# A change to a kernel

A Trainium2 kernel in Tile. Each change is traced through the code before it is run; then its result is given, and at the end why.

## The inputs

From the reference program:

~~~python
D_MODEL = 1024
BATCH = 1
SEQ = 512
DEPTH = 2
N_MEM = 256
NORM_EPS = 1e-6
NEG_INF = -1e30
ATTN_BLOCK = 128
LRU_WIDTH = 1024
LRU_BLOCKS = 16
LRU_BLOCK_DIM = LRU_WIDTH // LRU_BLOCKS
CONV_WIDTH = 4
LRU_C = 8.0
LRU_A_MIN = 0.9
LRU_A_MAX = 0.999
DIL_GROUPS = ((128, 1), (512, 4), (2048, 16))
DIL_HEADS = 4
DIL_HEAD_DIM = 128
DIL_WIDTH = DIL_HEADS * DIL_HEAD_DIM
DIL_QKV = len(DIL_GROUPS) * DIL_WIDTH
MEM_HEADS = 4
MEM_HEAD_DIM = 64
MEM_WIDTH = MEM_HEADS * MEM_HEAD_DIM
NSA_HEADS = 16
NSA_KV_GROUPS = 2
NSA_HEADS_PER_GROUP = NSA_HEADS // NSA_KV_GROUPS
NSA_HEAD_DIM = 64
NSA_WIDTH = NSA_HEADS * NSA_HEAD_DIM
NSA_KV = NSA_KV_GROUPS * NSA_HEAD_DIM
CMP_BLOCK = 32
CMP_STRIDE = 16
SLC_BLOCK = 64
SLC_TOP_N = 8
WIN_SIZE = 512
PHI_HIDDEN = 256
SEL_FORCE = 1e6
N_EVEN = (DEPTH + 1) // 2
N_ODD = DEPTH // 2
HAWK_IN_SPLITS = (LRU_WIDTH, LRU_WIDTH, DIL_QKV, DIL_QKV, DIL_QKV, DIL_WIDTH, MEM_WIDTH, MEM_WIDTH)
HAWK_IN = sum(HAWK_IN_SPLITS)
MEM_LEN = 256
def setup_inputs(seed=0):
    out = dict(first_inputs(seed))
    for name, value in second_inputs(seed + 1).items():
        if name != "x":
            out[name + "_2"] = value
    return out
def setup_inputs(seed=0):
    import zlib
    import numpy as np
    out = dict(_drawn_inputs(seed))
    spreads = {}
    factors = {'hawk_norm': 5.693,
     'hawk_gate_a_b': 8.0,
     'hawk_gate_x_b': 8.0,
     'hawk_mem_norm': 8.0,
     'nsa_norm': 7.273,
     'nsa_pe_k': 8.0,
     'nsa_pe_v': 2.949,
     'nsa_mem_norm': 8.0,
     'mem_2': 3.609,
     'lambda_q1_2': 4.649,
     'lambda_k1_2': 4.924,
     'lambda_q2_2': 8.0,
     'lambda_k2_2': 6.804,
     'diff_subln_g_2': 38.924,
     'w_mem_kv_2': 3.529,
     'w_br_mem_2': 3.528,
     'router_bias_2': 6.895}
    for name, (base, spread) in spreads.items():
        noise = np.random.default_rng([zlib.crc32(name.encode()), seed]).standard_normal(out[name].shape)
        drawn = base * np.exp(spread * noise) if base else spread * noise
        out[name] = __import__('jax').numpy.asarray(drawn.astype(out[name].dtype))
    for name, factor in factors.items():
        out[name] = (out[name] * factor).astype(out[name].dtype)
    return out
~~~

## The kernel

This version passes the check below. Parts that the changes do not touch are left out, as marked.

~~~python
import math
from contextlib import ExitStack, contextmanager, nullcontext
import concourse.bass as bass
import concourse.tile as tile
from concourse import mybir
from concourse.masks import make_identity
F32 = mybir.dt.float32
F32R = mybir.dt.float32r
BF16 = mybir.dt.bfloat16
I32 = mybir.dt.int32
AF = mybir.ActivationFunctionType
OP = mybir.AluOpType
# ... lines 13 to 15 left out
P = 128
T = 512
D = 1024
# ... lines 19 to 36 left out
T2 = (26, 29, 45, 26)
def slopes(n):
    return [float(2.0 ** (-8.0 * (i + 1) / n)) for i in range(n)]
class K:
    def __init__(self, tc, I, es):
        self.tc, self.nc, self.I = tc, tc.nc, I
        pool = lambda name, bufs=1, **kw: es.enter_context(tc.tile_pool(name=name, bufs=bufs, **kw))
        self.cp = pool("const")
        self.wp = pool("work")
        self.dp = pool("dram", space=DRAM)
        self.n = self.m = 0
# ... lines 48 to 54 stand in the diff
        with pool("e") as self.eh, pool("") as self.ph, pool("p", space=PSUM) as self.pp:
            yield
        self.eh, self.ph, self.pp, self.bufs = old
    def t2(self, dt=F32, name="t"):
# ... lines 59 to 66 stand in the diff
    def x2(self):
        return [self.t2(F32, "x") for _ in range(2)]
    def keep(self, shape, dt=F32, name="k"):
        return self.wp.tile([P] + list(shape), dt, name=name, tag=name, bufs=1)
    def small(self, shape, dt=F32, name="s", bufs=3):
        return self.ph.tile([P] + list(shape), dt, name=name, tag=name, bufs=bufs)
    def pj(self, name="pj"):
        return self.pp.tile([P, 512], F32, name=name, tag="pj", bufs=self.bufs["pj"])
    def ps(self, name="ps"):
        return self.pp.tile([P, 512], F32, name=name, tag="ps", bufs=self.bufs["ps"])
    def pt(self, name="pt"):
        return self.pp.tile([P, 512], F32, name=name, tag="pt", bufs=self.bufs["pt"])
    def po(self, name="po"):
        return self.pp.tile([P, 512], F32, name=name, tag="po", bufs=self.bufs["po"])
# ... lines 81 to 89 left out
    def after(self, marks):
        with self.tc.issue_after(marks[0].ins), self.tc.issue_after(marks[1].ins):
            yield
# ... lines 93 to 105 left out
    def behind(self):
        if self.last:
            self.last[1] -= 1
            with self.tc.issue_after(self.last[0].ins):
                yield self.nc.scalar
            if not self.last[1]:
                self.last = None
        else:
            yield self.nc.sync
    def chunk(self, pieces, kt=4):
        raw = self.wp.tile([P, 4, 256], F32, name="wr", tag="wr", bufs=4)
        wh = self.wp.tile([P, 4, 256], F32R, name="wh", tag="wh", bufs=3)
        wl = self.wp.tile([P, 4, 256], F32R, name="wl", tag="wl", bufs=3)
        c = 0
        eng = self.nc.gpsimd if self.last else self.nc.vector
# ... lines 121 to 125 left out
        with self.after(self.hold) if self.hold else nullcontext():
# ... lines 127 to 141 left out
    def mm3(self, ps, a, b, first, last):
        mm = self.nc.tensor.matmul
        mm(ps, a[0], b[0], start=first, stop=False)
        mm(ps, a[0], b[1], start=False, stop=False)
        mm(ps, a[1], b[0], start=False, stop=last)
    def fm(self, w, x, n=512, cols=2):
        for j in range(cols):
            ps = self.pj()
# ... lines 150 to 152 left out
            yield ps
# ... lines 154 to 167 left out
    def rsqrt(self, y, v, n):
# ... lines 169 to 174 left out
        for _ in range(3):
# ... lines 176 to 181 left out
    def rms(self, xs, q=None, eps=1e-6):
        nc = self.nc
        n = len(xs)
        s = self.small([4, 2], name="rms")
        q = q or self.t2(F32, "sq")
        for a, x in enumerate(xs):
            for h in range(2):
                sq = nc.scalar.activation(q, x[h], AF.Square, accum_out=s[:, h, a:a + 1])
        nc.vector.tensor_tensor(s[:, 2, :n], s[:, 0, :n], s[:, 1, :n], op=OP.add)
        nc.vector.tensor_scalar(s[:, 2, :n], s[:, 2, :n], 1.0 / D, eps, op0=OP.mult, op1=OP.add)
        self.rsqrt(s[:, 3, :n], s[:, 2, :n], n)
        d = self.small([2, P], name="diag", bufs=2)
        for a in range(n):
            dg = nc.vector.tensor_scalar(d[:, a], self.ident, s[:, 3, a:a + 1], None, op0=OP.mult)
        self.rms_end = [sq, dg]
        return s[:, 3], d
# ... lines 198 to 202 left out
    def features(self, xs, i0, out, g=None, b=None, diag=None):
        nc = self.nc
        c = slice(i0 * P, (i0 + 2) * P)
        for k in range(0, 8, 2):
            ps = self.pt()
            for u in range(2):
                f = (k + u) % 4 * P
                for a in range(2):
                    self.turn(ps[:, (2 * u + a) * P:(2 * u + a + 1) * P], xs[a][k // 4][:, f:f + P], diag and diag[a])
            for u in range(2):
                if len(out) < 8:
                    out.append(self.xt())
                h, l = [v[:, c] for v in out[k + u]]
                src = ps[:, u * 256:(u + 1) * 256]
                gk = 1.0 if g is None else g[:, k + u:k + u + 1]
                if b is not None:
                    t = self.t2(F32, "xb")[:, :256]
                    if u:
                        nc.vector.tensor_scalar(t, src, gk, b[:, k + u:k + u + 1], op0=OP.mult, op1=OP.add)
                    else:
                        nc.scalar.activation(t, src, AF.Identity, scale=gk, bias=b[:, k + u:k + u + 1])
                    self.hi(h, t)
                    self.lo(l, t, h)
                else:
                    self.hi(h, src, gk)
                    self.lo(l, src, h, gk)
# ... lines 229 to 233 left out
    def constants(self):
        nc, I, cp = self.nc, self.I, self.cp
        self.ident = cp.tile([P, P], F32, name="ident")
# ... lines 237 to 244 left out
        self.vec = {}
# ... lines 246 to 259 left out
        for r, src, n in srcs:
# ... lines 261 to 263 left out
            dst = cp.tile([P, n], F32, name=f"vec{len(self.vec)}")
            ps = self.pt()
            nc.tensor.transpose(ps[:, :n], src[:n], self.ident[:n, :n])
            nc.vector.tensor_copy(dst[:, :n], ps[:, :n])
            c = 0
            for name, a, m in r:
                self.vec[name, a // 8] = dst[:, c:c + m]
                c += m
            if r is rows[0]:
                yield
    def distances(self, causal):
        nc = self.nc
        t = self.ph.tile([P, 896], F32, name="pd")
# ... lines 277 to 285 left out
    def mem_x(self, name, gain, halves=None, pair=None):
        nc = self.nc
        def own():
            t = self.t2(F32R, "mx")
            return t[:, :256], t[:, 256:]
        pair = pair or own
        xs = []
        for i in range(2):
# ... lines 294 to 296 left out
            xs.append(m)
        diag = [None, None]
        if gain is not None:
            if self.mem_diag is None:
                self.mem_diag = self.ph.tile([P, 2, P], F32, name="memd")
                self.nc.gpsimd.tensor_copy(self.mem_diag, self.rms(xs, halves and halves()[0])[1])
            diag = [self.mem_diag[:, i] for i in range(2)]
        out = []
        for k in range(8):
# ... lines 306 to 308 left out
            h, l = pair()
# ... lines 310 to 312 left out
            out.append((h, l))
        return out
    def mem_kv(self, x, W, hd):
        nc = self.nc
        kw = 4 * hd
        khs, kls = [], []
        for c in range(0, kw, 256):
# ... lines 320 to 322 left out
            for j, ps in enumerate(self.fm(w, x, n=256)):
                if hd == 128:
# ... lines 325 to 333 left out
            if hd == 128:
                khs += h
                kls += l
        vs = [self.mk("mv") for _ in range(2)]
        for c in range(0, kw, 256):
            w = self.wcols(W, kw + c)
            ps = self.pj()
# ... lines 341 to 351 left out
    def qstack(self, ps, scale, n=512):
        out = []
        for a in range(2):
# ... lines 355 to 357 left out
            sc = scale[a] if isinstance(scale, list) else scale
            self.hi(hh, src, sc)
            self.lo(q[(1 - a) * 64:(2 - a) * 64, :n], src, hh, sc)
            out.append(q)
# ... lines 362 to 372 left out
    def softmax_neg(self, e, ps, bias, m, l, scale=1.0):
        nc = self.nc
        nc.vector.tensor_tensor_reduce(out=e, in0=ps, in1=bias, scale=scale, scalar=3e38, op0=OP.add, op1=OP.min,
                                       accum_out=m)
        nc.scalar.activation(e, e, AF.Exp, scale=-1.0, bias=m, accum_out=l)
# ... lines 378 to 384 stand in the diff
            for a in range(2):
                self.scores(ps[:, a * 256:(a + 1) * 256], q, kh[h], kl[h], i + a, 256)
            nc.vector.tensor_reduce(s[:, i:i + 2], ps.rearrange("p (a k) -> p a k", a=2), axis=AX.X, op=OP.max,
# ... lines 388 to 396 left out
        for j in range(2):
            pt = self.pt()
            for i in range(4):
                nc.tensor.transpose(pt[:, i * P:(i + 1) * P], e[:, i * 256 + j * P:i * 256 + (j + 1) * P], self.ident)
            t = self.t2(F32, "pT")
            nc.scalar.copy(t, pt)
            pts.append(t)
        for j in range(2):
            nc.tensor.matmul(po, vs[j][:, h * hd:(h + 1) * hd], pts[j], start=j == 0, stop=j == 1)
    def silu2(self, ps, n=512):
        nc = self.nc
        t = self.t2(F32, "sz")[:, :n]
        nc.scalar.activation(t, ps, AF.Tanh, scale=0.5)
        nc.vector.scalar_tensor_tensor(t, t, 1.0, ps, op0=OP.add, op1=OP.mult)
        return t
    def out_proj(self, y, W, k0, xs):
        nc = self.nc
        for c in range(0, D, 256):
            w = self.wcols(W, c, k0=k0, kt=len(y))
            for i in range(0, 4, 2):
                ps = self.pj()
# ... lines 418 to 421 left out
    def out_pairs(self, y, W, k0, xs, scale, after, each=None):
        nc = self.nc
        side = iter(())
        late = []
        for i in range(0, 4, 2):
            for c in range(0, D, 256):
                w = self.wcols(W, c, k0=k0, kt=len(y))
                ps = self.pj()
# ... lines 430 to 433 left out
                for step in late:
                    next(step, None)
                if each:
                    late = late[-1:] + [each(i, c)]
                next(side, None)
            if i:
                for _ in range(2):
                    for step in late:
                        next(step, None)
            side = after(i)
# ... lines 444 to 447 left out
    def dilated_masks(self):
        nc, cp = self.nc, self.ph
# ... lines 450 to 465 left out
    def hawk(self, x, after, prep, masks, rest):
        nc, I = self.nc, self.I
# ... lines 468 to 474 left out
        self.hold = None
        with self.after(start):
            mx = self.mem_x("mem", self.vec["hawk_mem_norm", 0], *prep)
        with self.after(end):
            for _ in rest:
                pass
# ... lines 481 to 483 left out
        kv = self.mem_kv(mx, I["hawk_w_mem_kv"][0], 64)
        yb += self.dilated(W, x, 1, sl, nscale, *masks)
        last = self.last_pe
        yb += self.mem_branch(x, W, 7168, kv, 64, 0.125)
        xs = [self.load_x(I["x"][0], i) for i in range(4)]
# ... lines 489 to 491 left out
        for name in ("hawk_gate_a_w", "hawk_gate_x_w"):
            t = self.et("gw")[:, :D].rearrange("p (c j) -> p c j", c=8)
# ... lines 494 to 497 left out
            gw.append(t)
        cw, cb = self.vec["hawk_conv_w", 0], self.vec["hawk_conv_b", 0]
        hb = self.ph.tile([P, 8], F32, name="hb")
        nc.vector.tensor_scalar(hb, self.vec["hawk_gate_x_b", 0], 0.5, None, op0=OP.mult)
        ya = []
        for c4 in range(0, 8, 2):
# ... lines 504 to 537 left out
            for c in range(c4, c4 + 2):
# ... lines 539 to 545 left out
                sz = self.silu2(pz)
                nc.vector.tensor_tensor(sz, sz, u, op=OP.mult)
                ya.append(self.split(sz, 0.5))
        mx = self.mem_x("mem", self.vec["nsa_mem_norm", 0], *prep)
        for _ in self.out_pairs(ya, I["hawk_w_out"][0], 0, xs, 1.0, lambda i: after(xs, i)):
            pass
        return mx
    def dilated(self, W, x, sp, sl, nscale, dx, d1, d2):
        nc = self.nc
        st = [self.small([4, 2, 2], name=f"st{g}") for g in range(3)]
        es = [[None] * 2 for _ in range(3)]
        for g in range(3):
            w = self.wcols(W, 2048 + g * 512 + sp * 256)
            qs, ks = [], []
# ... lines 560 to 576 left out
            for a in range(2):
                slope = sl[g * 4 + sp * 2 + a]
                bt = self.ph.tile([P, 384], F32, name="bt", tag="bt", bufs=2)
                if g == 0:
                    nc.scalar.activation(bt, dx, AF.Copy, scale=slope)
                    e = self.et("de")
                    for h in range(2):
                        ps = self.ps()
                        for b in range(2):
                            i = 2 * h + b
                            k0 = max(i - 1, 0) * P
                            nc.tensor.matmul(ps[:, b * 256:(b + 1) * 256], qs[a][:, i * P:(i + 1) * P],
# ... lines 589 to 594 left out
                else:
# ... lines 596 to 598 left out
                    for f in range(4):
                        o = slice(f * P, (f + 1) * P)
                        nc.tensor.matmul(ps[:, o], qs[a][:, o], ks[a][:, o], start=True, stop=True)
# ... lines 602 to 604 left out
                es[g][a] = e
# ... lines 606 to 610 left out
        for order in range(2):
# ... lines 612 to 628 left out
            wt.append(w)
        vt = []
        for g in range(3):
            v = [self.t2(F32, "dv").rearrange("p (i c) -> p i c", i=2) for _ in range(2)]
            w = self.wcols(W, 5120 + g * 512 + sp * 256)
            for i in range(0, 4, 2):
                ps = self.pj()
# ... lines 636 to 639 left out
            vt.append(v)
        zw = self.fm(self.wcols(W, 6656 + sp * 256), x)
        yb = []
        for a in range(2):
            pts = {}
            for g in range(3):
                n = 256 if g == 0 else P
                for i in range(4):
                    e = es[g][a][:, i * n:(i + 1) * n]
                    nc.vector.tensor_scalar(e, e, wt[min(g, 1)][:, i, g, a:a + 1], None, op0=OP.mult)
                for part in ((0, 1) if g == 0 else (0,)):
                    pt = self.pt()
                    for i in range(part, 4):
                        c = i * n + (P if (g == 0 and part == 0 and i) else 0)
                        nc.tensor.transpose(pt[:, i * P:(i + 1) * P], es[g][a][:, c:c + P], self.ident)
# ... lines 655 to 657 left out
            po = self.po()
            first = True
            for g in range(3):
                for i in range(4):
                    dst = po[:, i * P:(i + 1) * P] if g == 0 else po.rearrange("p (j f) -> p f j", f=4)[:, i]
                    for part in ((0, 1) if g == 0 and i else (0,)):
                        self.last_pe = nc.tensor.matmul(
                            dst, vt[g][(i - part) // 2][:, (i - part) % 2, a * P:(a + 1) * P], pts[g, part][:, i * P:(i + 1) * P],
                            start=first, stop=g == 2 and i == 3, skip_group_check=True)
                        first = False
            sz = self.silu2(next(zw))
            nc.vector.tensor_tensor(sz, sz, po, op=OP.mult)
            yb.append(self.split(sz, 0.5))
        return yb
    def mem_branch(self, x, W, c0, kv, hd, scale):
        nc = self.nc
        qs = []
        for ps in self.fm(self.wcols(W, c0), x):
            qs += self.qstack(ps, scale)
        zw = self.fm(self.wcols(W, c0 + 256), x)
        y = []
        for a in range(2):
            po = self.po()
            for b in range(2):
                self.mem_attn(qs[2 * a + b], kv, 64, 2 * a + b, po[b * 64:(b + 1) * 64], b)
            sz = self.silu2(next(zw))
            nc.vector.tensor_tensor(sz, sz, po, op=OP.mult)
            y.append(self.split(sz, 0.5))
        return y
    def compress_in(self, psk, psv):
        nc, I = self.nc, self.I
        X = []
        for name, ps in (("nsa_pe_k", psk), ("nsa_pe_v", psv)):
            xt = self.et("cx")[:, :D].rearrange("p (m g n) -> p m g n", m=16, g=2)
            nc.vector.memset(xt[:, :, :, 31:32], 0.0)
            pe = self.vec[name, 0]
# ... lines 694 to 696 left out
                                  ap=[list(ps[g * 64:(g + 1) * 64].ap[0]), [2, 16], [16, 31]])
                    nc.vector.tensor_tensor(xt[l * 64:(l + 1) * 64, :, g, :31], src,
                                            pe[l * 64:(l + 1) * 64, :, None].to_broadcast([64, 16, 31]), op=OP.add)
            X.append(xt)
        return X
    def compress(self, X, out):
        nc, I = self.nc, self.I
        ph = self.pj()
        w1 = {}
        for c in range(4):
            for b, name in enumerate(("nsa_phi_k_w1", "nsa_phi_v_w1")):
                raw = self.wp.tile([P, 4, 256], F32, name="wr", tag="wr", bufs=4)
                nc.sync.dma_start(raw, I[name][0][c * 512:(c + 1) * 512].rearrange("(k p) c -> p k c", p=P))
                w1[b] = raw
            for k in range(4):
                m = 4 * c + k
                for b in range(2):
                    nc.tensor.matmul(ph[b * 64:(b + 1) * 64, :256], X[b][:, m].rearrange("p g n -> p (g n)"),
                                     w1[b][:, k], start=m == 0, stop=m == 15)
            yield
        h = self.silu2(ph[:, :256], 256)
        pt = self.pt()
        for k in range(2):
            nc.tensor.transpose(pt[:, k * P:(k + 1) * P], h[:, k * P:(k + 1) * P], self.ident)
# ... lines 721 to 733 left out
        vm = []
        for g in range(2):
            v = self.small([2, 64], name=f"vm{g}")
# ... lines 737 to 739 left out
            vm.append(v)
        out.extend((pk, vm))
    def nsa(self, x, src, kv, after, prep):
        nc, I, cp = self.nc, self.I, self.ph
# ... lines 744 to 750 left out
        ksh = [self.ph.tile([P, 544], F32R, name="ksh", tag="xa", bufs=4) for _ in range(2)]
        ksl = [self.ph.tile([P, 544], F32R, name="ksl", tag="xa", bufs=4) for _ in range(2)]
        kwh = [self.rt("kwh", F32R) for _ in range(2)]
        kwl = [self.rt("kwl", F32R) for _ in range(2)]
        w = self.wcols([(W, 1280, 128), (W, 1536, 128)], 0)
        for b, ps in enumerate(self.fm(w, x)):
# ... lines 757 to 761 left out
        vt = [self.rt("nv").rearrange("p (a c) -> p a c", a=2) for _ in range(2)]
        for i in range(0, 4, 2):
            ps = self.pj()
            self.tm2(w, x, [lambda u, b=b: u[:, (i + b) * P:(i + b + 1) * P] for b in range(2)], ps)
            nc.scalar.copy(vt[i // 2], ps.rearrange("p (a c) -> p a c", a=2))
        G = cp.tile([P, 4, 48], F32, name="G")
        ps = next(self.fm(self.wcols(W, 1792, 128), x, cols=1))
        gl = self.t2(F32, "gl")
        nc.vector.tensor_copy(gl[:48], ps[:48])
        pt = self.pt()
        for i in range(4):
            nc.tensor.transpose(pt[:, i * 48:(i + 1) * 48], gl[:48, i * P:(i + 1) * P], self.ident[:48, :48])
# ... lines 774 to 783 left out
        next(steps)
        for _ in self.nsa_proj(x, W, 0, sl, side):
            next(steps, None)
        for _ in steps:
            pass
        pk, vm = cmp
        for g in range(2):
# ... lines 791 to 809 stand in the diff
        xs = [self.load_x(src, i) for i in range(4)]
        for _ in self.out_pairs(y, I["nsa_w_out"][0], 0, xs, 1.0, lambda i: after(xs, i)):
            pass
        return mx
    def nsa_proj(self, x, W, c, sl, out):
        qs, sz = [], []
        for j, ps in enumerate(self.fm(self.wcols(W, c * 256), x)):
            qs += self.qstack(ps, [-0.125 / sl[c * 4 + 2 * j + a] for a in range(2)])
            yield
        for ps in self.fm(self.wcols(W, 1840 + c * 256), x):
            sz.append(self.silu2(ps))
# ... lines 821 to 838 stand in the diff
            ps = self.ps()
            lo = 32 if i == 3 else 0
            m = max(256, 32 + n - lo)
            self.scores(ps[:, :m], q, ksh[g][:, lo:], ksl[g][:, lo:], i, m)
            self.softmax_neg(es[0][:, off[i]:off[i] + n], ps[:, 32 - lo:32 - lo + n], pd[:, b0:b0 + n],
# ... lines 844 to 851 left out
            self.softmax_neg(es[1][:, off[i]:off[i] + n], ps[:, :n], pd[:, b0:b0 + n],
# ... lines 853 to 857 left out
        for br in range(2):
            for i in range(4):
                e = es[br][:, off[i]:off[i] + (i + 1) * P]
                nc.vector.tensor_scalar(e, e, st[:, 1, br, i:i + 1], None, op0=OP.mult)
        if b:
            m = self.small([2, 4, 2], name="cm")
            nc.vector.tensor_reduce(m[:, 0], scv, axis=AX.X, op=OP.min)
            nc.vector.tensor_tensor(scv, scv, m[:, 0, :, :, None].to_broadcast([P, 4, 2, 32]), op=OP.subtract)
            for u in range(2):
                nc.scalar.activation(scv[:, :, u], scv[:, :, u], AF.Exp, scale=-sl[h - 1 + u])
            nc.vector.tensor_reduce(m[:, 1], scv, axis=AX.X, op=OP.add)
# ... lines 869 to 913 stand in the diff
        pos = p.tile([P, 4], I32, name="pos")
        nc.sync.dma_start(pos, self.I["positions_2"][0].rearrange("(i p) -> p i", p=P))
        tmp = self.rt("rc")
# ... lines 917 to 924 left out
        for which, quarter in ((0, 0.25), (2, 0.0)):
            r = trig[:, which]
# ... lines 927 to 973 left out
    def diff_proj(self, x, W, c, out):
        nc = self.nc
        def tok(w, ip):
            ps = self.pj()
# ... lines 978 to 981 left out
        for ip in range(2):
            t = [self.t2(F32, "kr") for _ in range(2)]
            self.rope(tok(w, ip), ip, t)
            kr += t
            yield
        w = self.wcols(W, c * 256)
        for ip in range(2):
            t = self.t2(F32, "qr")
            self.rope(tok(w, ip), ip, [t])
            qr.append(t)
            if ip == 0:
                ks = []
                for hh in range(4):
                    pt = self.pt()
                    for i in range(4):
                        nc.tensor.transpose(pt[:, i * P:(i + 1) * P], kr[i][:, hh * P:(hh + 1) * P], self.ident)
                    ks.append(self.split(pt, 1.0, "k"))
            yield
        w = self.wcols(W, 2048 + c * 256)
        vt, qs = [], []
        for ip in range(2):
# ... lines 1003 to 1005 left out
            vt.append(v.rearrange("p (b c) -> p b c", b=2))
            if ip == 0:
                for pair in range(2):
                    pt = self.pt()
                    for i in range(4):
                        nc.tensor.transpose(pt[:, i * P:(i + 1) * P],
                                            qr[i // 2][:, (i % 2) * 256 + pair * P:(i % 2) * 256 + (pair + 1) * P], self.ident)
                    qs += self.qstack(pt, -0.125)
            else:
                out.append((qs, ks, vt))
            yield
    def diff_head(self, l, b, qkv, gs, ya):
        nc = self.nc
        off = (0, 128, 384, 768)
        qs, ks, vt = qkv
        st = self.small([2, 2, 4], name="dst")
        es = [self.et("be") for _ in range(2)]
        for i in range(4):
            n = (i + 1) * P
            m = max(256, n)
            for u in range(2):
                ps = self.ps()
                kh, kl = ks[2 * b + u]
                self.scores(ps[:, :m], qs[2 * b + u], kh, kl, i, m)
                self.softmax_neg(es[u][:, off[i]:off[i] + n], ps[:, :n], self.cm[:, 384 - i * P:384 - i * P + n],
# ... lines 1031 to 1039 left out
        po = self.po()
        late = []
        for grp in ((0,), (1, 3), (2,), ()):
# ... lines 1043 to 1053 left out
            late = [(j, i, t[:, o * P:(o + 1) * P]) for o, (j, i) in enumerate(pairs)]
        ss = self.small([2, 4], name="ss")
        on = self.t2(F32, "on")
# ... lines 1057 to 1064 left out
        yield
        pt = self.pt()
        for i in range(4):
            nc.tensor.transpose(pt[:, i * P:(i + 1) * P], on[:, i * P:(i + 1) * P], self.ident)
        t = self.t2(F32, "yt")
        self.hi(t, pt, gs)
        ya.append(t)
    def diff_attn(self, l, x, W, fill):
        gs = self.small([1], name="gs", bufs=1)
        self.nc.vector.tensor_scalar(gs, self.vec["diff_subln_g_2", 0][:, l:l + 1], 1.0 - self.lam_init[l], None, op0=OP.mult)
        ya, qkv = [], []
        for _ in self.diff_proj(x, W, 0, qkv):
            pass
        for c in range(4):
            side = self.diff_proj(x, W, c + 1, qkv) if c < 3 else fill
            heads = [self.diff_head(l, b, qkv[c], gs, ya) for b in range(2)]
            for step in ORDER:
                if step < 2:
                    next(heads[step], None)
                else:
                    next(side, None)
        return ya
    def conv_branch(self, l, x, W):
        nc = self.nc
        cw = self.vec["conv_w_2", 0][:, l * 12:(l + 1) * 12]
        y = []
        for c in range(2):
            us = []
            for ps in self.fm(self.wcols(W, 4096 + c * 256), x):
                u = self.t2(F32, "cu")
                nc.scalar.copy(u, ps)
                us.append(u)
            vs = []
            for j, ps in enumerate(self.fm(self.wcols(W, 3584 + c * 256), x)):
                z = self.et("cz")[:, :544]
# ... lines 1100 to 1107 left out
                vs.append(v)
            for j, ps in enumerate(self.fm(self.wcols(W, 3072 + c * 256), x)):
                nc.vector.tensor_tensor(vs[j], vs[j], ps, op=OP.mult)
                y.append(self.split(vs[j]))
        return y
    def mem_branch2(self, kv, x, W):
        y = []
        for c in range(2):
            qs = [self.split(ps, float(128 ** -0.5), "q") for ps in self.fm(self.wcols(W, 4608 + c * 256), x)]
            for a in range(2):
                po = self.po()
                self.mem_attn(qs[a], kv, 128, 2 * c + a, po, 0)
                y.append(self.split(po))
        return y
    def gated(self, y, wb, gates, m):
        nc = self.nc
        for c in range(4):
            ts = gates(c)
            for j, ps in enumerate(self.fm(self.wcols(wb, c * 256, kt=len(y)), y)):
                t = ts[j]
                nc.vector.scalar_tensor_tensor(t, t, 1.0, ps, op0=OP.add, op1=OP.mult)
                if len(m) <= 2 * c + j:
                    m.append(t)
                else:
                    nc.vector.tensor_tensor(m[2 * c + j], m[2 * c + j], t, op=OP.add)
    def gates(self, b, c, x, W, ts):
        for ps in self.fm(self.wcols(W, 5120 + b * D + c * 256), x):
            t = self.t2(F32, "gt")
            self.nc.scalar.activation(t, ps, AF.Tanh, scale=0.5)
            ts.append(t)
            yield ts
    def gate_fill(self, x, W, ts):
        for c in range(4):
            yield from self.gates(0, c, x, W, ts)
# ... lines 1142 to 1171 left out
    def bcast(self, ap, l=0, q=None):
        ts, q = [], q or self.nc.sync
        for h in range(2):
            t = self.t2(F32, "bc")
            q.dma_start(t, bass.AP(tensor=ap.tensor, offset=ap.offset + l * D + h * 512, ap=[[0, P], [1, 512]]))
            ts.append(t)
        return ts
    def block(self, l, x, src, kv, finish):
        nc, I = self.nc, self.I
# ... lines 1181 to 1187 stand in the diff
            ya = self.diff_attn(l, x, W, fill)
            for _ in fill:
                pass
            yc = self.conv_branch(l, x, W)
# ... lines 1192 to 1202 left out
            if l == 0:
                mx = self.mem_x("mem_2", None, lambda: halves(self.et("mld")[:, :D]))
            sc = self.keep([4, 16], name="rsc")
            side = self.out_pairs(mg, I["w_out_2"][l], 0, xs, ALPHA, lambda i: self.after_mix(l, xs, i, gb, pl, sc, x1),
                           lambda i, c: self.logits(l, xs, pl, i, c))
            next(side)
            next(side)
            rt = self.route(sc)
            for _ in side:
                pass
            kv = self.mem_kv(mx, I["w_mem_kv_2"][1], 128) if l == 0 else None
        with self.phase(f"moe{l}", t2=T2[3], pj=5, ps=0, pt=3, po=0):
            st = [(f, i, self.ln_stats(f[i:i + 2], 1e-5 / ALPHA ** 2)) for i, f in self.moe(l, x1, rt)]
            with self.tc.issue_after(self.last[0].ins):
                gb = [self.bcast(I[n], l, nc.scalar) for n in ("ln2_g_2", "ln2_b_2")]
            for f, i, s in st:
                finish(f, i, s, gb, vec("ln2_g_2"), vec("ln2_b_2"))
        return kv
    def after_mix(self, l, xs, i0, gb, pl, sc, x1):
# ... lines 1222 to 1229 left out
        yield
        c = slice(i0, i0 + 2)
        tt(sc[:, c], pl[:, i0 * 16:(i0 + 2) * 16].rearrange("p (i e) -> p i e", i=2), bc(st[:, 1]), op=OP.mult)
        tt(sc[:, c], sc[:, c], u, op=OP.add)
        yield
        late = i0 > 0
        for a in range(2):
# ... lines 1237 to 1239 left out
            for v in range(2):
                eng = AFFINE[late][a][v]
                with self.tc.issue_after(self.ranked.ins) if late else nullcontext():
                    getattr(nc, eng[0]).tensor_tensor(t[v], x[v], gb[0][v], op=OP.mult)
                    getattr(nc, eng[1]).tensor_tensor(t[v], t[v], gb[1][v], op=OP.add)
            h, lo = [self.wp.tile([P, D], F32R, name="x1", tag="xt", bufs=8) for _ in range(2)]
            x1[i0 + a] = h, lo
            for v in range(2):
                o = slice(v * 512, (v + 1) * 512)
                self.hi(h[:, o], t[v])
                with self.tc.issue_after(self.routed.ins) if late else nullcontext():
                    self.lo(lo[:, o], t[v], h[:, o])
    def moe_constants(self):
# ... lines 1253 to 1276 left out
        for l in range(2):
            for j, name in enumerate(("ln1_g_2", "ln1_b_2")):
                v = self.vec[name, 0][:, l * 8:(l + 1) * 8, None].to_broadcast([P, 8, 16])
# ... lines 1280 to 1295 left out
    def first_max(self, v, oh, t, mx):
        nc = self.nc
        bc = lambda u: u[:, :, None].to_broadcast([P, 4, 16])
        nc.vector.tensor_reduce(mx, v, axis=AX.X, op=OP.max)
        nc.vector.tensor_tensor(t, v, bc(mx), op=OP.is_equal)
# ... lines 1301 to 1306 left out
        pt = self.pt()
# ... lines 1308 to 1383 left out
        tt(a, oh2, sc, op=OP.mult)
# ... lines 1385 to 1393 left out
        slot = self.small([4, 2], I32, name="rslot", bufs=1)
# ... lines 1395 to 1404 left out
                raw = self.wp.tile([P, 2, 512], F32, name="wr", tag="wr", bufs=4)
# ... lines 1406 to 1416 left out
                wh = self.wp.tile([P, 2, 512], F32R, name="wh", tag="wh", bufs=3)
# ... lines 1418 to 1425 left out
    def f4(self, dt=F32R, name="f4"):
        return self.ph.tile([P, D], dt, name=name, tag="f4", bufs=6)
# ... lines 1428 to 1455 left out
        pt = self.pt()
# ... lines 1457 to 1468 left out
    def moe(self, l, xs, rt):
        nc, I, tc = self.nc, self.I, self.tc
        oh1, oh2, sc, slotf, rank, ovi = rt
# ... lines 1472 to 1494 left out
        for e in range(16):
# ... lines 1496 to 1505 left out
            if e == 13:
                after = self.last_pe
# ... lines 1508 to 1519 left out
        pt = self.pt()
# ... lines 1521 to 1536 left out
        for i in range(4):
            for j in range(2):
                g = self.eh.tile([P, D], F32, name="yg", tag="mr", bufs=RAW[0]) if j else self.f4(F32, "yg")
                nc.gpsimd.indirect_dma_start(out=g, out_offset=None, in_=self.yd,
                                             in_offset=bass.IndirectOffsetOnAxis(ap=slot[:, i, j:j + 1], axis=0))
                gs.append(g)
# ... lines 1543 to 1549 left out
        def combine(p, h):
            for i in range(p, p + 2):
                ps = self.pj()
# ... lines 1553 to 1559 left out
        for c in range(2):
            py = self.pj()
# ... lines 1562 to 1571 left out
            last = nc.scalar.activation(h, py, AF.Identity, bias=0.0, scale=ws)
            self.lo(lo, py, h, ws)
            y.append((h, lo))
        self.last = [last, 4]
        combine(0, 1)
        yield 0, f
# ... lines 1578 to 1582 left out
        self.last = [last, 4]
        yield 2, f
    def softplus_neg(self):
        nc = self.nc
        lam = self.vec["hawk_lambda", 0]
        s = self.ph.tile([P, 5, 8], F32, name="sp")
# ... lines 1589 to 1604 left out
def body(tc, I, out, stop=None):
    with ExitStack() as es:
        k = K(tc, I, es)
        nc = k.nc
        mid = [k.dp.tile([T, D], F32, name=f"mid{i}") for i in range(3)]
        vec = lambda name: k.vec[name, 0]
        def feed(xs, x, gain, i):
            r, d = k.rms(xs[i:i + 2])
            yield r
            k.features(xs[i:i + 2], i, x, gain, None, [d[:, 0], d[:, 1]])
            yield r
        def after_hawk(x):
            def after(xs, i):
                for a in range(2):
                    k.put(out[0] if stop == "hawk" else mid[0], i + a, xs[i + a])
                return feed(xs, x, vec("nsa_norm"), i)
            return after
        def after_nsa(x):
            def after(xs, i):
                if stop in ("nsa", "nsa1"):
                    for a in range(2):
                        k.put(out[0], i + a, xs[i + a])
                    return
                for r in feed(xs, x, vec("final_norm"), i):
                    yield
                for a in range(2):
                    t = xs[i + a]
                    for h in range(2):
                        nc.vector.scalar_tensor_tensor(t[h], t[h], r[:, a:a + 1], fg[h], op0=OP.mult, op1=OP.mult)
                    k.put(mid[1], i + a, t)
            return after
        def between(x):
            def after(f, i, st, gb, g, b):
                for a in range(2):
                    k.normal(f[i + a], st, a, True)
                k.features(f[i:i + 2], i, x, g, b)
                for a in range(2):
                    k.affine(f[i + a], f[i + a], gb, nc.gpsimd, nc.gpsimd)
                    k.put(out[0] if stop == "ln1" else mid[2], i + a, f[i + a])
            return after
# ... lines 1645 to 1650 left out
                else:
                    k.normal_affine(t, t, st, a, gb)
                k.put(out[0], i + a, t)
        src = mid[0]
# ... lines 1655 to 1661 stand in the diff
                    pass
                k.moe_constants()
                k.rope_tables()
                if stop == "first1":
                    k.clear_slots()
                for i in range(0, 4, 2):
                    d = k.rms(xs[i:i + 2])[1]
                    k.features(xs[i:i + 2], i, x, vec("nsa_norm") if stop == "nsa1" else None, None,
                               [d[:, 0], d[:, 1]] if stop == "nsa1" else None)
                if stop == "nsa1":
                    kv = k.mem_kv(k.mem_x("mem", vec("nsa_mem_norm")), I["nsa_w_mem_kv"][0], 64)
# ... lines 1673 to 1687 stand in the diff
                    t = k.rt("mx", F32R)
                    return t[:, :256], t[:, 256:]
                mx = k.hawk(x, after_hawk(x2), (half, pair), masks, rest)
                if stop == "hawk":
                    return
                kv = k.mem_kv(mx, I["nsa_w_mem_kv"][0], 64)
                x = x2
# ... lines 1695 to 1701 stand in the diff
                held = []
                def pair():
                    if not held:
                        t = k.et("mx", F32R)
                        held.extend([t[:, 512:1024], t[:, :512]])
                    t = held.pop()
                    return t[:, :256], t[:, 256:]
                mx = k.nsa(x, src, kv, after_nsa(x2), lambda: k.mem_x("mem_2", None, half, pair))
                if stop in ("nsa", "nsa1"):
                    return
                kv = k.mem_kv(mx, I["w_mem_kv_2"][0], 128)
# ... lines 1713 to 1726 left out
    arrays, I = {}, {}
# ... lines 1728 to 1730 left out
        I[name] = nc.dram_tensor("in_" + name, a.shape, mybir.dt.from_np(a.dtype), kind="ExternalInput").ap()
# ... lines 1732 to 1736 left out
~~~

## The check

Each version is built for the chip and then run in the instruction-level simulator with its race detector on. The run must end, and the outputs must be finite and agree with the reference within bounds. A version can fail by a data race, a semaphore race, a deadlock, NaN or inf, wrong values, a read of memory that it has not written, or a refusal by the build. The simulator fills memory that was never written with NaN and refuses most reads of bytes that still belong to an earlier tile. Tile gives a tile its slot at its first write; tiles of one tag take their slots in the order in which the code first writes them, while other ready work may be reordered; a deadlock over slots is found when the kernel is built.

## Change 1, to the kernel above

~~~diff
--- before.py
+++ after.py
@@ -48,7 +48,7 @@
         self.split_end, self.hold = [None, None], None
         self.later, self.last, self.mem_diag = [], None, None
     @contextmanager
-    def phase(self, name, t2, e=0, r=0, pj=3, ps=2, pt=2, po=1):
+    def phase(self, name, t2, e=(), r=0, pj=3, ps=2, pt=2, po=1):
         old = [getattr(self, a, None) for a in ("eh", "ph", "pp", "bufs")]
         self.bufs = {"t2": t2, "e": e, "r": r, "pj": pj, "ps": ps, "pt": pt, "po": po}
         pool = lambda n, **kw: self.tc.tile_pool(name=name + n, bufs=1, reuse_waits="tile", **kw)
@@ -59,8 +59,8 @@
         return self.ph.tile([P, 512], dt, name=name, tag="t2", bufs=self.bufs["t2"])
     def rt(self, name="r", dt=F32):
         return self.ph.tile([P, 512], dt, name=name, tag="r", bufs=self.bufs["r"])
-    def et(self, name="e", dt=F32):
-        return self.eh.tile([P, 1280], dt, name=name, tag="e", bufs=self.bufs["e"])
+    def et(self, name="e", dt=F32, u=0):
+        return self.eh.tile([P, 1280], dt, name=name, tag=f"e{u}", bufs=self.bufs["e"][u])
     def xt(self):
         t = self.wp.tile([P, 2, 512], F32R, name="x", tag="xt", bufs=8)
         return t[:, 0], t[:, 1]
@@ -378,7 +378,7 @@
     def mem_attn(self, q, kv, hd, h, po, half):
         nc = self.nc
         kh, kl, vs = kv
-        e = self.et("em")
+        e = self.et("em", u=len(self.bufs["e"]) - 1)
         s = self.small([12], name="ms")
         for i in range(0, 4, 2):
             ps = self.ps()
@@ -791,19 +791,18 @@
             self.hi(ksh[g][:, :32], pk[:, g * 32:(g + 1) * 32])
             self.lo(ksl[g][:, :32], pk[:, g * 32:(g + 1) * 32], ksh[g][:, :32])
         env = ksh, ksl, kwh, kwl, vt, vm, pd, cd, Gv, sl
-        yf, late = [], None
+        yf, done = [], []
         for c in range(4):
             qs, sz = side.pop()
             pair = {}
             nxt = self.nsa_proj(x, W, c + 1, sl, side) if c < 3 else iter(())
             for a in range(4):
-                head = self.nsa_head(c, a, qs[a], sz, pair, env, yf)
-                next(head)
+                head = self.nsa_head(c, a, qs[a], sz, pair, env)
                 next(nxt, None)
-                if late:
-                    next(late, None)
-                late = head
-        next(late, None)
+                self.nsa_values(done[-2:], env, yf)
+                done.append(head)
+        for n in (2, 1):
+            self.nsa_values(done[-2:] if n == 2 else [done[-1], None], env, yf)
         y = self.mem_branch(x, W, 2864, kv, 64, 0.125)
         y = [self.split(t, 0.5) for t in yf] + y
         mx = prep()
@@ -821,18 +820,18 @@
             if len(sz) == 2:
                 out.append((qs, sz))
             yield
-    def nsa_head(self, c, a, q, sz, pair, env, yf):
+    def nsa_head(self, c, a, q, sz, pair, env):
         nc = self.nc
         ksh, ksl, kwh, kwl, vt, vm, pd, cd, Gv, sl = env
         off = (0, 128, 384, 768)
         g, h, b = c // 2, c * 4 + a, a % 2
         if b == 0:
-            pair["sc"] = self.t2(F32, "sc")
+            pair.update(sc=self.t2(F32, "sc"), sz=sz[a // 2], po=self.po())
             nc.gpsimd.memset(pair["sc"].rearrange("p (i h n) -> p i h n", i=4, h=4)[:, :, 2:], 0.0)
         sc = pair["sc"]
         scv = sc.rearrange("p (i h n) -> p i h n", i=4, h=4)[:, :, :2]
         st = self.small([2, 2, 4], name="nst")
-        es = [self.et("ne") for _ in range(2)]
+        es = [self.et("ne", u=u) for u in range(2)]
         for i in range(4):
             n = (i + 1) * P
             b0 = 384 - i * P
@@ -869,45 +868,53 @@
             nc.vector.reciprocal(m[:, 1], m[:, 1])
             nc.vector.tensor_tensor(m[:, 1], m[:, 1], Gv[:, 0, h - 1:h + 1].rearrange("p h i -> p i h"), op=OP.mult)
             nc.vector.tensor_tensor(scv, scv, m[:, 1, :, :, None].to_broadcast([P, 4, 2, 32]), op=OP.mult)
-        yield
-        if b == 0:
-            pair["po"] = self.po()
-        po = pair["po"]
-        def values(br, grp, t):
-            o = 0
-            for j in grp:
-                n = (4 - j) * P
-                v = vt[j // 2][:, j % 2, br * P + g * 64:br * P + (g + 1) * 64]
-                nc.tensor.matmul(po[b * 64:(b + 1) * 64, j * P:], v, t[:, o:o + n], start=br == 0 and j == 0, stop=False)
-                o += n
+        return g, b, es, dict(pair)
+    def nsa_values(self, heads, env, yf):
+        nc = self.nc
+        vt, vm = env[4:6]
+        off = (0, 128, 384, 768)
+        heads = [(br, *hd) for br, hd in zip((1, 0), heads if len(heads) == 2 else [None] + heads) if hd]
+        def values(late):
+            for n in range(len(late[0][2])):
+                for (br, g, b, es, pair), t, grp in late:
+                    o = sum(4 - j for j in grp[:n]) * P
+                    j = grp[n]
+                    v = vt[j // 2][:, j % 2, br * P + g * 64:br * P + (g + 1) * 64]
+                    nc.tensor.matmul(pair["po"][b * 64:(b + 1) * 64, j * P:], v, t[:, o:o + (4 - j) * P],
+                                     start=br == 0 and j == 0, stop=False)
         late = None
-        for br in range(2):
-            for grp in ((0,), (1, 3), (2,)):
+        for grp in ((0,), (1, 3), (2,)):
+            new = []
+            for head in heads:
+                es = head[3][head[0]]
                 pt = self.pt()
                 o = 0
                 for j in grp:
                     for i in range(j, 4):
-                        nc.tensor.transpose(pt[:, o:o + P], es[br][:, off[i] + j * P:off[i] + (j + 1) * P], self.ident)
+                        nc.tensor.transpose(pt[:, o:o + P], es[:, off[i] + j * P:off[i] + (j + 1) * P], self.ident)
                         o += P
                 t = self.t2(F32, "pT")
                 nc.scalar.copy(t[:, :o], pt[:, :o])
-                if late:
-                    values(*late)
-                late = br, grp, t
-        if b:
+                new.append((head, t, grp))
+            if late:
+                values(late)
+            late = new
+        last = heads[0] if heads and heads[0][0] and heads[0][2] else None
+        if last:
             pt = self.pt()
             for i in range(4):
-                nc.tensor.transpose(pt[:, i * P:(i + 1) * P], sc[:, i * P:(i + 1) * P], self.ident)
+                nc.tensor.transpose(pt[:, i * P:(i + 1) * P], last[4]["sc"][:, i * P:(i + 1) * P], self.ident)
             ptc = self.t2(F32, "ptc")
             nc.scalar.copy(ptc, pt)
-        values(*late)
-        if b == 0:
-            return
-        for u in range(2):
-            nc.tensor.matmul(po[u * 64:(u + 1) * 64], vm[g][:, u], ptc, start=False, stop=True)
-        t = sz[a // 2]
-        nc.vector.tensor_tensor(t, t, po, op=OP.mult)
-        yf.append(t)
+        if heads:
+            values(late)
+        if last:
+            g, pair = last[1], last[4]
+            for u in range(2):
+                nc.tensor.matmul(pair["po"][u * 64:(u + 1) * 64], vm[g][:, u], ptc, start=False, stop=True)
+            t = pair["sz"]
+            nc.vector.tensor_tensor(t, t, pair["po"], op=OP.mult)
+            yf.append(t)
     def rope_tables(self):
         nc, cp = self.nc, self.cp
         p = self.ph
@@ -1181,7 +1188,7 @@
         W = I["w_in_2"][l]
         halves = lambda t: [t[:, :512], t[:, 512:]]
         vec = lambda name: self.vec[name, 0][:, l * 8:(l + 1) * 8]
-        with self.phase(f"mix{l}", t2=T2[2], e=4):
+        with self.phase(f"mix{l}", t2=T2[2], e=(4,)):
             self.cm = self.distances(True)
             ts = []
             fill = self.gate_fill(x, W, ts)
@@ -1655,7 +1662,7 @@
         x = []
         if stop and stop.endswith("1"):
             src = I["hawk_out"][0]
-            with k.phase("pre", t2=34, e=2, r=8):
+            with k.phase("pre", t2=34, e=(2,), r=8):
                 xs = [k.load_x(src, i) for i in range(4)]
                 k.split(xs[0][0])
                 for _ in k.constants():
@@ -1673,15 +1680,16 @@
                 else:
                     kv = k.mem_kv(k.mem_x("mem_2", None), I["w_mem_kv_2"][0], 128)
         else:
-            with k.phase("hawk", t2=T2[0], e=4, r=11):
+            with k.phase("hawk", t2=T2[0], e=(4,), r=11):
                 rest = k.constants()
                 next(rest)
                 xs = [k.load_x(I["x"][0], i) for i in range(4)]
                 masks = k.dilated_masks()
                 for i in range(0, 4, 2):
-                    for _ in feed(xs, x, vec("hawk_norm"), i):
-                        pass
-                k.hold = k.rms_end
+                    with k.after(k.rms_end) if i else nullcontext():
+                        r, d = k.rms(xs[i:i + 2])
+                    k.hold = [k.rms_end[0], (k.hold or k.rms_end)[1]]
+                    k.features(xs[i:i + 2], i, x, vec("hawk_norm"), None, [d[:, 0], d[:, 1]])
                 x2 = []
                 half = lambda: [k.rt("ml") for _ in range(2)]
                 def pair():
@@ -1695,7 +1703,7 @@
         if stop == "first1":
             src1 = src
         else:
-            with k.phase("nsa", t2=T2[1], e=5, r=6):
+            with k.phase("nsa", t2=T2[1], e=(2, 3), r=6, pj=2, po=2):
                 fg = k.bcast(I["final_norm"])
                 x2 = []
                 half = lambda: [k.rt("ml") for _ in range(2)]
~~~

### Trace

1. The diff, hunk by hunk.
 - `phase`: the default `e` becomes `()`.
 - `et`: gains `u`, uses tag `f"e{u}"` with `bufs["e"][u]`, still [P,1280] F32 in `eh`.
 - `mem_attn`: takes tag `e{len-1}`.
 - `nsa`: head loop now calls `nsa_values` with the last two heads.
 - `nsa_head`: no longer a generator. It takes `po` and `sz` into `pair`, and puts `es[0]` in e0 and `es[1]` in e1.
 - `nsa_values`: interleaves branch 1 of one head with branch 0 of the next.
 - mix, pre and hawk phases: `e=(4,)`, `(2,)`, `(4,)`.
 - hawk start: `feed` is replaced by explicit `rms` and `features`, with new marks.
 - nsa phase: `e=(2, 3)`, `pj=2`, `po=2`.

2. `e=()`: who calls `et` in a phase that passes no `e`? The moe phase passes none. No `et` call is printed there. The phases hawk and mix have one tag with 4 slots as before, and `u=len(...)-1` is 0 there. No change of behaviour in those.

3. PSUM of the nsa phase: pj 2 + ps 2 + pt 2 + po 2 = 8 banks, all of PSUM. SBUF: 2 + 3 = 5 tiles of 5120 bytes per partition, the same as `e=5`. Space does not grow.

4. Does `pj=2` starve `compress`? It holds `ph` from its first step to the `silu2`, while `nsa_proj` runs `fm`, which takes one `pj` at a time and evacuates it through `qstack` or `silu2`. One slot stays free for that rotation. `compress_in` reads `psk` and `psv`, which fit two slots. The lines that call it are left out. Nothing printed blocks.

5. The loop by hand, heads numbered 0 to 15.
 - Trip 0: `done[-2:]` is `[]`; the zip gives `(1, None)`, filtered out; `heads` is empty. Each `new` is `[]`, so `if late` is false, `last` is None, and `if heads` skips.
 - Trip 1: one head, so the list is `[None, head0]`; branch 0 of head 0.
 - Trip 2: `[head0, head1]`; branch 1 of head 0, branch 0 of head 1.
 - Trip 15: branch 1 of head 13, branch 0 of head 14.
 - Afterwards n=2 gives branch 1 of 14 and branch 0 of 15; n=1 gives `[head15, None]`, branch 1 of 15.
 Every branch of every head is met once.

6. Tuple indices: a head is `(g, b, es, dict)`, so after `(br, *hd)` index 1 is g, 2 is b, 3 is es, 4 is the pair. `head[3][head[0]]` is `es[br]`, `last[4]["sc"]` is right, and `last` requires br 1 and b 1. `dict(pair)` is copied before `update` at a=2 replaces the entries. Pair results are appended in pair order. These hold.

7. Slots for the heads. e0 has 2: head n+2 writes `es[0]` in the slot of head n, whose branch 0 transposes are issued in trip n+1. e1 has 3: head n+3 reuses head n's slot, whose branch 1 is issued in trip n+2. Both are satisfied in program order.

8. `po` with 2 slots: pair p covers heads 2p and 2p+1. Its first write is in trip 2p+1, its last use in trip 2p+3 (branch 1 of head 2p+1). The next pair's first write also falls in trip 2p+3, so two are live; pair p+2 begins in trip 2p+5. It fits.

9. Accumulation in one `po` bank: `start=br == 0 and j == 0` is true once per half, b=0 on partitions 0 to 63 and b=1 on 64 to 127. The Trainium skill's PSUM page says the clear covers the bank only on the quadrants written, so the second half's start leaves the first half's bits alone. `j == 0` covers all 512 columns. The final `vm` matmuls come after both halves' values, in TensorE order. Sound.

10. The hawk marks: in the first trip `hold` is `[sq0, dg0]`; in the second, `after(k.rms_end)` queues the second rms behind the first, and `hold` becomes `[sq2, dg0]`. All marks are earlier instructions than those queued behind them. No cycle appears.

11. Other users of e0 in the nsa phase. `compress_in` writes two `self.et("cx")`, released after compress's matmuls, before the first head. That matches 2 slots. `mem_attn` takes e1, 3 slots, one per call, fine. The remaining user is `pair()` in `body`, passed to `prep` as `lambda: k.mem_x("mem_2", None, half, pair)`. It is unchanged: `t = k.et("mx", F32R)`, hence u=0, tag e0, `bufs` 2. How many tiles does it need at once?

12. In `pair`, `held.extend([t[:, 512:1024], t[:, :512]])` gives two halves per tile, and each call pops one and returns its 256-column `h` and `l`. `mem_x` calls `h, l = pair()` for each `k in range(8)` and appends to `out`. Calls 0 and 1 use tile A, 2 and 3 tile B, 4 and 5 tile C, 6 and 7 tile D. Four tiles are written, all of tag e0. With the former `e=5` they all fitted.

13. When is A released? `out` is returned as `mx` through `k.nsa`, and read by `kv = k.mem_kv(mx, I["w_mem_kv_2"][0], 128)` after `nsa` ends. There `fm` runs over `x` for `kw` = 512, in two column chunks, then the values loop. The readers of A in the second chunk and in the values loop follow, on TensorE, the matmuls of the first chunk, which need C and D for k=4 to 7. The body of `fm` is partly left out, but one product over 1024 input rows needs all eight pairs, whatever its inner order.

14. So the first write of C waits for A's release; A's release waits for the last `mem_kv` reads; those stand behind matmuls that read C. Could another order help? Each weight chunk's PSUM sum needs C and holds one of the two `pj` slots until it has read it, and A is needed for every chunk. The e1 slots are another tag and cannot be borrowed. The cycle closes for any schedule.

15. Weighing: the head pipeline, PSUM banks and marks close. The e0 tag has two slots for four tiles that are live together, a fault on every schedule, met when slots are assigned at build. No earlier refusal was found. Forecast: a deadlock over the slots of tag e0 in the nsa phase, found by the build.

Verdict before the run: it deadlocks (chance of passing: 4 in 100).

### Result

The version deadlocked.

~~~text
DeadlockException: Deadlock detected!
Tile mx_8358 (needed by I-8359, InstTensorCopy from kernel.py::85) is waiting for a slot of tag 'e0' of pool 'nsae' (bufs=2); all of that tag's slots are held by mx_8336, mx_8347.
Tile pt_8366 (needed by I-8367, InstMatmult from kernel.py::200) is waiting for a slot of tag 'pt' (without tag= or offset=, a tile's tag is its name) of pool 'nsap' (bufs=2); all of that tag's slots are held by pt_8355, pt_8361.
Tile pj_9269 (needed by I-9270, InstMatmult from kernel.py::144) is waiting for a slot of tag 'pj' (without tag= or offset=, a tile's tag is its name) of pool 'nsap' (bufs=2); all of that tag's slots are held by pj_9201, pj_9228.
Tile wh_9326 (needed by I-9329, InstTensorCopy from kernel.py::127) is waiting for a slot of tag 'wh' (without tag= or offset=, a tile's tag is its name) of pool 'work' (bufs=3); all of that tag's slots are held by wh_9194, wh_9256, wh_9262.
Tile wr_9470 (needed by I-9473, InstDMACopy from kernel.py::124) is waiting for a slot of tag 'wr' (without tag= or offset=, a tile's tag is its name) of pool 'work' (bufs=4); all of that tag's slots are held by wr_9325, wr_9331, wr_9388, wr_9394.
If the tiles on a line above must be live at the same time, raise bufs= for their tag or give some of them another tag.
  line 1741, in kernel: with tile.TileContext(nc) as tc:
~~~

## Trying a fix

Steps 11 to 14 found this fault: mx_8336 and mx_8347 are tiles A and B, mx_8358 is C, refused by the two slots of 'e0'. The repair must supply four slots; 'e1' has three, free of heads and mem_attn by then, so C and D move there.

~~~diff
--- before.py
+++ after.py
@@ -1708,8 +1708,8 @@
                 x2 = []
                 half = lambda: [k.rt("ml") for _ in range(2)]
-                held = []
+                held, tags = [], [1, 1, 0, 0]
                 def pair():
                     if not held:
-                        t = k.et("mx", F32R)
+                        t = k.et("mx", F32R, tags.pop())
                         held.extend([t[:, 512:1024], t[:, :512]])
                     t = held.pop()
~~~

The pops give 0, 0, 1, 1, so two mx tiles fill e0 and two take e1, leaving one e1 slot. No space is added. The e1 tiles wait only for earlier readers, the last heads and mem_attn, none of which needs mx. The list suffices for the single prep call. What remains is a fault that the deadlock hid, such as a race or wrong values in the interleaved heads; steps 5 to 9 speak against one. Chance of passing: 88 in 100.

The patched version passed the check.

The run confirms the forecast: with two `mx` tiles in `e0` and two in `e1`, the build finds no deadlock and the check passes, though the patched version was not run on a chip. The patch cures the fault and gives up no part of the change. It does not show whether another split of the four tiles would pass. More slots in `e=(2, 3)` would be another place, at the cost of SBUF; that was not run, and whether the space is there is not shown.

## Why change 1 failed

In SBUF and PSUM, tiles of one tag that must be live together may not exceed its `bufs`. The rule follows from two things: a tile gets its slot at its first write, and a slot comes free only after its holder's last use. Before the change every `et` tile of the nsa phase shared one tag with five slots, which is room for the four `mx` tiles; after it the default call in `pair()` names `e0`, which has two.

On a chip. The build stops while the instructions are being ordered, so no program exists and nothing reaches a chip.

The trace in hindsight. The forecast before the first run was right, and steps 11 to 14 decided it. Step 13 rested on the left-out body of `fm`, and said so; the message bears out its conclusion.

Step 4 closed `pj=2` with "Nothing printed blocks", and said that the lines that call `compress_in` are left out. The patched version keeps `ph = self.pj()` and `pj=2` and passes, so its conclusion holds; the `pj` line of the message was a consequence of the wait on `e0`. The pass also bears out the head pipeline of steps 5 to 9 in the simulator.

To carry over. When one tag's slots are split among several tags, list every caller of the allocator, default arguments included, and count the tiles each keeps live at once against its new share.
